# A change to a kernel

A Trainium2 kernel in Tile. Each change is traced through the code before it is run; then its result is given, and at the end why.

## The inputs

From the reference program:

~~~python
D_MODEL = 1024
BATCH = 1
SEQ = 1024
DEPTH = 1
EXPAND = 2
D_MIX = EXPAND * D_MODEL
HEAD_DIM = 64
D_SSD = D_MIX // 2
D_SB = D_MIX - D_SSD
N_SSD_HEADS = D_SSD // HEAD_DIM
N_SB_HEADS = D_SB // HEAD_DIM
SSD_GROUPS = 2
SSD_STATE = 128
CONV_WIDTH = 4
D_CONV = D_SSD + 2 * SSD_GROUPS * SSD_STATE
SSD_CHUNK = 128
SB_BLOCK = 128
D_FF = -(-8 * D_MODEL // (3 * 256)) * 256
N_MOD = 6
EPS = 1e-6
IN_SPLITS = [int(s) for s in np.cumsum([D_SSD, D_CONV, N_SSD_HEADS, D_SB, D_SB])]
D_IN_PROJ = IN_SPLITS[-1] + D_SB
kernel_name = "hymba_ssd_stickbreaking_adaln_block"
_drawn_inputs = setup_inputs
def setup_inputs(seed: int = 0) -> dict:
    key = jax.random.key(seed)
    ks = jax.random.split(key, 24)
    f32 = jnp.float32
    nrm = lambda k, shape, s: jax.random.normal(k, shape, f32) * s
    dt0 = jnp.exp(jax.random.uniform(ks[8], (DEPTH, N_SSD_HEADS), f32,
                                     float(np.log(1e-3)), float(np.log(1e-1))))
    dt_bias = dt0 + jnp.log(-jnp.expm1(-dt0))
    return {
        "x": nrm(ks[0], (BATCH, SEQ, D_MODEL), 1.0),
        "c": nrm(ks[1], (BATCH, D_MODEL), 1.0),
        "w_ada": nrm(ks[2], (DEPTH, D_MODEL, N_MOD * D_MODEL), 0.5 * D_MODEL ** -0.5),
        "b_ada": nrm(ks[3], (DEPTH, N_MOD * D_MODEL), 0.01),
        "norm1_w": 1.0 + nrm(ks[4], (DEPTH, D_MODEL), 0.02),
        "w_in": nrm(ks[5], (DEPTH, D_MODEL, D_IN_PROJ), D_MODEL ** -0.5),
        "conv_w": nrm(ks[6], (DEPTH, CONV_WIDTH, D_CONV), CONV_WIDTH ** -0.5),
        "conv_b": nrm(ks[7], (DEPTH, D_CONV), 0.01),
        "dt_bias": dt_bias,
        "a_log": jnp.log(jax.random.uniform(ks[9], (DEPTH, N_SSD_HEADS), f32, 1.0, 16.0)),
        "d_skip": 1.0 + nrm(ks[10], (DEPTH, N_SSD_HEADS), 0.02),
        "ssd_norm_w": 1.0 + nrm(ks[11], (DEPTH, D_SSD), 0.02),
        "q_norm_w": 1.0 + nrm(ks[12], (DEPTH, HEAD_DIM), 0.02),
        "k_norm_w": 1.0 + nrm(ks[13], (DEPTH, HEAD_DIM), 0.02),
        "w_out": nrm(ks[14], (DEPTH, D_MIX, D_MODEL), D_MIX ** -0.5),
        "norm2_w": 1.0 + nrm(ks[15], (DEPTH, D_MODEL), 0.02),
        "w_gate": nrm(ks[16], (DEPTH, D_MODEL, D_FF), D_MODEL ** -0.5),
        "w_up": nrm(ks[17], (DEPTH, D_MODEL, D_FF), D_MODEL ** -0.5),
        "w_down": nrm(ks[18], (DEPTH, D_FF, D_MODEL), D_FF ** -0.5),
    }
def setup_inputs(seed=0):
    import zlib
    import numpy as np
    out = dict(_drawn_inputs(seed))
    spreads = {}
    factors = {'b_ada': 4.602,
     'norm1_w': 8.0,
     'conv_b': 47.218,
     'd_skip': 64.0,
     'ssd_norm_w': 24.376,
     'q_norm_w': 8.0,
     'k_norm_w': 8.0,
     'norm2_w': 8.0}
    for name, (base, spread) in spreads.items():
        noise = np.random.default_rng([zlib.crc32(name.encode()), seed]).standard_normal(out[name].shape)
        drawn = base * np.exp(spread * noise) if base else spread * noise
        out[name] = __import__('jax').numpy.asarray(drawn.astype(out[name].dtype))
    for name, factor in factors.items():
        out[name] = (out[name] * factor).astype(out[name].dtype)
    return out
~~~

## The kernel

This version passes the check below. Parts that the changes do not touch are left out, as marked.

~~~python
from contextlib import ExitStack
import concourse.bass as bass
import concourse.tile as tile
from concourse import mybir
from concourse.masks import make_identity
F32 = mybir.dt.float32
F32R = mybir.dt.float32r
I32 = mybir.dt.int32
AF = mybir.ActivationFunctionType
ALU = mybir.AluOpType
PSUM = bass.MemoryType.PSUM
DRAM = bass.MemoryType.DRAM
P = 128
S = 1024
D = 1024
KT = D // P
TB = S // P
H = 16
HD = 64
# ... lines 20 to 24 left out
def build(tc, t, dbg=None, stop=None):
    nc = tc.nc
    dbg = dbg or {}
    dma = nc.sync.dma_start
    st = ExitStack()
    def mm(out, lhsT, rhs, start, stop):
        nc.tensor.matmul(out, lhsT, rhs, start=start, stop=stop)
    def mm3(out, sh, sl, mh, ml, start, stop):
        mm(out, sh, mh, start, False)
        mm(out, sh, ml, False, False)
        mm(out, sl, mh, False, stop)
    def f32(ap):
        return ap.bitcast(F32)
    def lo_of(lo, src, hi):
        nc.vector.tensor_tensor(out=lo, in0=src, in1=f32(hi), op=ALU.subtract)
    x_d = t["x"][0]
    w_ada = t["w_ada"][0]
    w_in = t["w_in"][0]
    w_out = t["w_out"][0]
    w_gate, w_up, w_down = t["w_gate"][0], t["w_up"][0], t["w_down"][0]
    def kview(w, c0, n):
        return w[:, c0:c0 + n].rearrange("(k p) c -> p k c", p=P)
    const = st.enter_context(tc.tile_pool(name="const", bufs=1))
# ... lines 48 to 56 stand in the diff
    nc.gpsimd.memset(ones, 1.0)
    tri = const.tile([P, P], F32, name="tri")
    nc.gpsimd.affine_select(out=tri, in_=ones, compare_op=ALU.is_ge, fill=0.0, base=0,
                            pattern=[[1, P]], channel_multiplier=-1)
    sfx = const.tile([P, P], F32, name="sfx")
    nc.gpsimd.affine_select(out=sfx, in_=ones, compare_op=ALU.is_ge, fill=0.0, base=-1,
                            pattern=[[-1, P]], channel_multiplier=1)
    cols0 = const.tile([P, 80], F32, name="cols0")
    cols1 = const.tile([P, 62], F32, name="cols1")
    badaT = cols0[:, 8:56]
    n1T, n2T, ssdnT = cols0[:, 56:64], cols0[:, 64:72], cols0[:, 72:80]
    convw, convb = cols1[:, 0:48], cols1[:, 48:60]
    qnw, knw = cols1[:, 60:61], cols1[:, 61:62]
    cond = const.tile([P, KT], F32, name="cond")
    modT = const.tile([P, 32], F32, name="modT")
    sc2 = const.tile([P, KT], F32, name="sc2")
    sh2 = modT[:, 8:16]
    tiny = st.enter_context(tc.tile_pool(name="tiny", bufs=2))
    def rsqrt(n, src, scale, tag):
        v = tiny.tile([P, n], F32, tag=tag + "v", name="rs_v")
        y = tiny.tile([P, n], F32, tag=tag + "y", name="rs_y")
        u = tiny.tile([P, n], F32, tag=tag + "u", name="rs_u")
        nc.vector.tensor_scalar(out=v, in0=src, scalar1=scale, scalar2=EPS, op0=ALU.mult, op1=ALU.add)
        nc.vector.tensor_scalar(out=y.bitcast(I32), in0=v.bitcast(I32), scalar1=-0.5,
                                scalar2=RSQRT_MAGIC, op0=ALU.mult, op1=ALU.add)
        for _ in range(3):
            nc.vector.tensor_tensor(out=u, in0=y, in1=y, op=ALU.mult)
            nc.vector.scalar_tensor_tensor(out=u, in0=u, scalar=-0.5, in1=v, op0=ALU.mult, op1=ALU.mult)
            nc.vector.scalar_tensor_tensor(out=y, in0=u, scalar=1.5, in1=y, op0=ALU.add, op1=ALU.mult)
        return y
    apool = st.enter_context(tc.tile_pool(name="apool", bufs=16))
    def page(name):
        return apool.tile([P, S], F32R, tag="page", name=name)
    hh = [page(f"hh{k}") for k in range(KT)]
    hl = [page(f"hl{k}") for k in range(KT)]
    xw = ExitStack()
    xwp = xw.enter_context(tc.tile_pool(name="xwp", bufs=3))
    psx = xw.enter_context(tc.tile_pool(name="psx", bufs=4, space=PSUM))
    xw_tiles = {}
    def load_x_weights(g, b):
        fb = [4 * g, 4 * g + 1, 4 * g + 2, 4 * g + 3, 8 + g, 10 + g][b]
        c0 = D + fb * P
        raw = xwp.tile([P, KT, P], F32, tag="xraw", bufs=2, name="xraw")
        hi = xwp.tile([P, KT, P], F32R, tag="xhi", name="xhi")
        lo = xwp.tile([P, KT, P], F32R, tag="xlo", name="xlo")
        dma(out=raw, in_=kview(w_in, c0, P))
        for k2 in range(0, KT, 4):
            s = slice(k2, k2 + 4)
            nc.scalar.copy(hi[:, s], raw[:, s])
            lo_of(lo[:, s], raw[:, s], hi[:, s])
        xw_tiles[g, b] = (hi, lo, fb)
    with tc.tile_pool(name="start", bufs=1) as sp, tc.tile_pool(name="ps0", bufs=1, space=PSUM) as ps0:
        rows0 = sp.tile([80, P], F32, name="rows0")
        dma(out=rows0[0:8, :], in_=t["c"][0].rearrange("(r p) -> r p", p=P))
        dma(out=rows0[8:56, :], in_=t["b_ada"][0].rearrange("(r p) -> r p", p=P))
        dma(out=rows0[56:64, :], in_=t["norm1_w"][0].rearrange("(r p) -> r p", p=P))
        dma(out=rows0[64:72, :], in_=t["norm2_w"][0].rearrange("(r p) -> r p", p=P))
        dma(out=rows0[72:80, :], in_=t["ssd_norm_w"][0].rearrange("(r p) -> r p", p=P))
# ... lines 115 to 127 left out
        dma(out=rows1[0:48, :], in_=t["conv_w"][0].rearrange("j (r p) -> (j r) p", p=P))
        dma(out=rows1[48:60, :], in_=t["conv_b"][0].rearrange("(r p) -> r p", p=P))
# ... lines 130 to 132 left out
        for rows, n, cols in ((rows0, 80, cols0), (rows1, 62, cols1)):
            pt = ps0.tile([P, 512], F32, tag="tr", bufs=2, name="pt")
            nc.tensor.transpose(out=pt[:, :n], in_=rows, identity=ident[:n, :n])
            nc.vector.tensor_copy(cols, pt[:, :n])
        nc.vector.tensor_scalar(out=qnw, in0=qnw, scalar1=HD ** -0.5, scalar2=None, op0=ALU.mult)
        nc.scalar.activation(cond, cols0[:, 0:8], AF.Sigmoid)
        nc.vector.tensor_tensor(out=cond, in0=cond, in1=cols0[:, 0:8], op=ALU.mult)
        ssq = sp.tile([P, TB], F32, name="ssq")
        for i in range(0, TB, 2):
            for ii in (i, i + 1):
                junk = sp.tile([P, D], F32, tag="junk", name="junk")
                nc.scalar.activation(junk, xt[ii], AF.Square, accum_out=ssq[:, ii:ii + 1])
            r = rsqrt(2, ssq[:, i:i + 2], 1.0 / D, "n1")
            for ii in (i, i + 1):
# ... lines 147 to 161 stand in the diff
            nc.vector.scalar_tensor_tensor(out=scc, in0=pc[:, 2:4], scalar=1.0,
                                           in1=badaT[:, 8 + 2 * j:10 + 2 * j], op0=ALU.add, op1=ALU.add)
            nc.vector.tensor_tensor(out=scc, in0=scc, in1=n1T[:, 2 * j:2 * j + 2], op=ALU.mult)
            for kk in range(2):
                k = 2 * j + kk
                for half in range(2):
                    pt = ps0.tile([P, 512], F32, tag="tr", bufs=2, name="pt")
                    for i in range(4):
                        nc.tensor.transpose(out=pt[:, i * P:(i + 1) * P],
                                            in_=xt[4 * half + i][:, k * P:(k + 1) * P], identity=ident)
# ... lines 172 to 178 stand in the diff
            dma(out=dbg["hT"][0, k], in_=f32(hh[k]))
            dma(out=dbg["hT"][1, k], in_=f32(hl[k]))
    if stop == "hT":
        xw.close(); st.close(); return
    def x_matmuls(g, bs):
        res = {}
        for b in bs:
            for half in range(2):
                res[b, half] = psx.tile([P, 512], F32, tag="px", name="px")
        def one(b, half, k):
            hi, lo, _ = xw_tiles[g, b]
            s = slice(half * 512, half * 512 + 512)
# ... lines 191 to 201 left out
    def x_block(g, bs):
        res = x_matmuls(g, bs)
        for b in bs:
            fb = xw_tiles[g, b][2]
            u = xwp.tile([P, S + 3], F32, tag="xu", bufs=2, name="xu")
            nc.gpsimd.memset(u[:, 0:3], 0.0)
            for half in range(2):
                nc.scalar.copy(u[:, 3 + 512 * half:515 + 512 * half], res[b, half])
            v = xwp.tile([P, S], F32, tag="xv", bufs=2, name="xv")
            nc.gpsimd.tensor_scalar(out=v, in0=u[:, 0:S], scalar1=convw[:, fb:fb + 1],
                                    scalar2=convb[:, fb:fb + 1], op0=ALU.mult, op1=ALU.add)
            for j in range(1, 4):
                nc.vector.scalar_tensor_tensor(out=v, in0=u[:, j:j + S], scalar=convw[:, 12 * j + fb:12 * j + fb + 1],
                                               in1=v, op0=ALU.mult, op1=ALU.add)
            sg = xwp.tile([P, S], F32, tag="xsg", bufs=1, name="xsg")
            nc.scalar.activation(sg, v, AF.Sigmoid)
# ... lines 218 to 260 stand in the diff
    dtw = dtt.tile([P, KT, H], F32, name="dtw")
    dma(out=dtw, in_=kview(w_in, 2560, H))
    dtw2 = dtt.tile([P, KT, 2 * H], F32R, name="dtw2")
    nc.scalar.copy(dtw2[:, :, 0:H], dtw)
    lo_of(dtw2[:, :, H:], dtw, dtw2[:, :, 0:H])
    dtu = dtt.tile([2 * H, S], F32, name="dtu")
    for half in range(2):
        s = slice(half * 512, half * 512 + 512)
        pu = ps("pu")
        for k in range(KT):
            mm(pu[0:2 * H, :], dtw2[:, k], hh[k][:, s], k == 0, False)
            mm(pu[0:2 * H, :], dtw2[:, k], hl[k][:, s], False, k == KT - 1)
# ... lines 273 to 280 left out
        dma(out=bc16[:, i], in_=t[n].broadcast_to([P, H]))
# ... lines 282 to 285 left out
        nc.scalar.activation(a, x, AF.Sigmoid, scale=-1.0)
# ... lines 287 to 314 left out
    mm(pcs[:, 0:CH], tri, adt, True, True)
    mm(pcs[:, CH:2 * CH], sfx, adt, True, True)
    mm(pcs[:, 2 * CH:3 * CH], ones, adt, True, True)
    cs = dtp.tile([P, CH], F32, name="cs")
    nc.vector.tensor_copy(cs, pcs[:, 0:CH])
    ex3 = dtp.tile([P, 3 * CH], F32, name="ex3")
    pos_exp(ex3, pcs[:, 0:3 * CH], 3 * CH, "x")
    ecs, edec, etot = ex3[:, 0:CH], ex3[:, CH:2 * CH], ex3[:, 2 * CH:]
    ptc = ps("ptc")
    nc.tensor.transpose(out=ptc[:, 0:CH], in_=cs, identity=ident)
    csT = dtt.tile([P, CH], F32, name="csT")
    nc.scalar.copy(csT, ptc[:, 0:CH])
# ... lines 327 to 333 stand in the diff
        for k in range(KT):
            raw = zp.tile([P, 512], F32, tag="zraw", bufs=3, name="zraw")
            w = zp.tile([P, 2, 512], F32R, tag="zw", bufs=8, name="zw")
            dma(out=raw, in_=w_in[k * P:(k + 1) * P, g * 512:(g + 1) * 512])
            nc.scalar.copy(w[:, 0], raw)
            lo_of(w[:, 1], raw, w[:, 0])
            res.append(w)
        return res
    def h8(ap):
        return ap.rearrange("p (h d) -> p h d", d=HD)
    def hb(col):
        return col.unsqueeze(2).to_broadcast([P, 8, HD])
    def ssd_group(g):
        zw = load_z_weights(g)
        prev = None
        for c in range(TB):
            tok = slice(c * P, (c + 1) * P)
            hc = slice(c * H + g * 8, c * H + g * 8 + 8)
            xc = sq.tile([P, 6, P], F32, tag="xc", bufs=2, name="xc")
            dma(out=xc, in_=xbc_s[g, :, :, tok].rearrange("b p t -> p b t"))
            BT, CT = xc[:, 4], xc[:, 5]
            pt = ps("pt")
            nc.tensor.transpose(out=pt[:, 0:P], in_=BT, identity=ident)
            mm(pt[:, P:2 * P], BT, CT, True, True)
            btok = sq.tile([P, P], F32, tag="btok", name="btok")
            nc.scalar.copy(btok, pt[:, 0:P])
            scT = sq.tile([P, P], F32, tag="scT", name="scT")
            nc.vector.tensor_tensor(out=scT, in0=pt[:, P:2 * P], in1=tri, op=ALU.mult)
            px = ps("px_t")
            for i in range(4):
# ... lines 364 to 370 stand in the diff
            if prev is not None:
                pyo = ps("pyo")
                mm(pyo, CT, prev, True, True)
                yo = sq.tile([P, 512], F32, tag="yo", bufs=1, name="yo")
                nc.vector.tensor_tensor(out=h8(yo), in0=h8(pyo), in1=hb(ecs[:, hc]), op=ALU.mult)
                nc.vector.tensor_tensor(out=yy, in0=yy, in1=yo, op=ALU.add)
            if c + 1 < TB:
                pst = ps("pst")
                mm(pst, btok, xdd, True, True)
                new = sq.tile([P, 512], F32, tag="state", name="state")
                if prev is None:
                    nc.scalar.copy(new, pst)
                else:
                    nc.vector.tensor_tensor(out=h8(new), in0=h8(prev), in1=hb(etot[:, hc]), op=ALU.mult)
                    nc.vector.tensor_tensor(out=new, in0=new, in1=pst, op=ALU.add)
                prev = new
            pyd = ps("pyd")
            for q in range(2):
                seg = sq.tile([P, 4, P], F32, tag="seg", bufs=3, name="seg")
                r0 = (c * H + g * 8 + q * 4) * P
# ... lines 391 to 399 stand in the diff
                    mm(pyd[:, hs], seg[:, i], xdt[:, hs], True, True)
            nc.vector.tensor_tensor(out=yy, in0=yy, in1=pyd, op=ALU.add)
            pz = psx.tile([P, 512], F32, tag="px", name="pz")
            for k in range(KT):
                mm3(pz, hh[k][:, tok], hl[k][:, tok], zw[k][:, 0], zw[k][:, 1], k == 0, k == KT - 1)
            sz = sq.tile([P, 512], F32, tag="sz", bufs=2, name="sz")
# ... lines 406 to 421 stand in the diff
        x_block(1, (b,))
    ssd_group(1)
    if "yssd" in dbg:
        dma(out=dbg["yssd"], in_=yssd_s)
        dma(out=dbg["dt"], in_=dtv)
    ssd.close()
    xw.close()
# ... lines 429 to 467 stand in the diff
                pp = psp.tile([P, 512], F32, tag="pp", name="pp")
# ... lines 469 to 504 stand in the diff
        a = (n // 2 + P - 1) // P * P
        return [(a, n), (0, a)]
    def attention(p):
        for hd in range(2):
            kp = kp_t[p, hd]
            for i in range(4):
                ws = []
# ... lines 512 to 519 stand in the diff
                        pl = psl.tile([P, 512], F32, tag="pl", name="pl")
                        mm(pl[:, 0:c1 - c0], qs_t[p, i][:, hd, 0, qc], kp[:, c0:c1], True, False)
                        mm(pl[:, 0:c1 - c0], qs_t[p, i][:, hd, 1, qc], kp[:, c0:c1], False, True)
                        nc.scalar.activation(pr[:, c0:c1], pl[:, 0:c1 - c0], AF.Sigmoid, scale=-1.0)
                        nc.scalar.activation(be[:, c0:c1], pl[:, 0:c1 - c0], AF.Sigmoid)
                    rev = pr[:, 0:n][:, ::-1]
                    nc.vector.tensor_tensor_scan(out=rev, data0=rev, data1=idz[:, S - n:][:, ::-1], initial=0.0,
                                                 op0=ALU.mult, op1=ALU.max)
                    nc.vector.tensor_tensor(out=be[:, 0:n], in0=be[:, 0:n], in1=pr[:, 1:n + 1], op=ALU.mult)
                    ws.append(be)
                wts = []
                for jp in range(i + 1):
                    pt = pst_.tile([P, 512], F32, tag="pt", name="ptw")
                    for j2 in range(2):
                        js = slice((2 * jp + j2) * P, (2 * jp + j2 + 1) * P)
                        if jp < i or j2 == 0:
                            nc.tensor.transpose(out=pt[:, j2 * 256:j2 * 256 + P], in_=ws[0][:, js], identity=ident)
                            nc.tensor.transpose(out=pt[:, j2 * 256 + P:j2 * 256 + 256], in_=ws[1][:, js], identity=ident)
                        else:
                            nc.tensor.transpose(out=pt[:, 256:384], in_=ws[1][:, js], identity=ident)
                    m = 512 if jp < i else 384
                    wh = ap2.tile([P, 512], F32R, tag="wth", bufs=4, name="wth")
                    wl = ap2.tile([P, 512], F32R, tag="wtl", bufs=4, name="wtl")
                    nc.scalar.copy(wh[:, 0:m], pt[:, 0:m])
                    lo_of(wl[:, 0:m], pt[:, 0:m], wh[:, 0:m])
                    wts.append((wh, wl))
                pa = psa.tile([P, 512], F32, tag="pa", name="pa")
                for j in range(2 * i + 2):
                    sv = v_t[p, j // 2][:, j & 1, hd]
                    wh, wl = wts[j // 2]
                    if j < 2 * i + 1:
                        o, c = pa[:, 0:256], slice((j & 1) * 256, (j & 1) * 256 + 256)
                    else:
# ... lines 553 to 651 stand in the diff
    dma(out=g2b, in_=mod_rows[:, 3 * D:4 * D].broadcast_to([P, D]))
    a_t = {}
    def gate_up(f):
        hi = fp2.tile([P, KT, 2, P], F32R, tag="ghi", name="ghi")
        lo = fp2.tile([P, KT, 2, P], F32R, tag="glo", name="glo")
        for k4 in range(0, KT, 4):
            raw = fp2.tile([P, 4, 2, P], F32, tag="graw", bufs=2, name="graw")
            s = slice(k4, k4 + 4)
            dma(out=raw[:, :, 0], in_=kview(w_gate, f * P, P)[:, s])
            dma(out=raw[:, :, 1], in_=kview(w_up, f * P, P)[:, s])
            nc.scalar.copy(hi[:, s], raw)
            lo_of(lo[:, s], raw, hi[:, s])
        for half in range(2):
            s = slice(half * 512, half * 512 + 512)
            pg = psg.tile([P, 512], F32, tag="gu", name="pg")
# ... lines 667 to 679 left out
    def down(fs, last):
        for ct in range(2):
            cs_ = slice(ct * 512, ct * 512 + 512)
# ... lines 683 to 691 left out
            for i in range(TB):
                po = pso.tile([P, 512], F32, tag="po", name="pdn")
# ... lines 694 to 724 left out
~~~

## The check

Each version is built for the chip and then run in the instruction-level simulator with its race detector on. The run must end, and the outputs must be finite and agree with the reference within bounds. A version can fail by a data race, a semaphore race, a deadlock, NaN or inf, wrong values, a read of memory that it has not written, or a refusal by the build. The simulator fills memory that was never written with NaN and refuses most reads of bytes that still belong to an earlier tile. Tile gives a tile its slot at its first write; tiles of one tag take their slots in the order in which the code first writes them, while other ready work may be reordered; a deadlock over slots is found when the kernel is built.

## Change 1, to the kernel above

~~~diff
--- before.py
+++ after.py
@@ -48,9 +48,9 @@
     dram = st.enter_context(tc.tile_pool(name="dram", bufs=1, space=DRAM))
     xbc_s = dram.tile([NG, 6, P, S], F32, name="xbc_s")
     csT_s = dram.tile([P, P], F32, name="csT_s")
-    yssd_s = dram.tile([D, S], F32, name="yssd_s")
+    yssd_s = dram.tile([TB, P, KT, P], F32, name="yssd_s")
     mod_s = dram.tile([32, P], F32, name="mod_s")
-    ysb_s = dram.tile([D, S], F32, name="ysb_s")
+    ysb_s = dram.tile([TB, 2, 2, HD, KT, P], F32, name="ysb_s")
     ident = const.tile([P, P], F32, name="ident")
     make_identity(nc, ident)
     ones = const.tile([P, P], F32, name="ones")
@@ -147,15 +147,20 @@
                 nc.vector.tensor_scalar(out=xt[ii], in0=xt[ii], scalar1=r[:, ii - i:ii - i + 1],
                                         scalar2=None, op0=ALU.mult)
         for j in range(4):
-            acc = sp.tile([P, 512], F32, tag="acc", bufs=2, name="acc")
             raw = ada_raw[j].rearrange("p k a b -> p k (a b)")
-            nc.vector.tensor_scalar(out=acc, in0=raw[:, 0], scalar1=cond[:, 0:1], scalar2=None, op0=ALU.mult)
-            for k in range(1, KT):
-                nc.vector.scalar_tensor_tensor(out=acc, in0=raw[:, k], scalar=cond[:, k:k + 1], in1=acc,
-                                               op0=ALU.mult, op1=ALU.add)
             pc = ps0.tile([P, 4], F32, tag="pc", bufs=2, name="pc")
-            for i in range(4):
-                mm(pc[:, i:i + 1], acc[:, i * P:(i + 1) * P], ones[:, 0:1], True, True)
+            if j < 2:
+                for i in range(4):
+                    for k in range(KT):
+                        mm(pc[:, i:i + 1], raw[:, k, i * P:(i + 1) * P], cond[:, k:k + 1], k == 0, k == KT - 1)
+            else:
+                acc = sp.tile([P, 512], F32, tag="acc", bufs=2, name="acc")
+                nc.vector.tensor_scalar(out=acc, in0=raw[:, 0], scalar1=cond[:, 0:1], scalar2=None, op0=ALU.mult)
+                for k in range(1, KT):
+                    nc.vector.scalar_tensor_tensor(out=acc, in0=raw[:, k], scalar=cond[:, k:k + 1], in1=acc,
+                                                   op0=ALU.mult, op1=ALU.add)
+                for i in range(4):
+                    mm(pc[:, i:i + 1], acc[:, i * P:(i + 1) * P], ones[:, 0:1], True, True)
             shc = sp.tile([P, 2], F32, tag="shc", bufs=4, name="shc")
             scc = sp.tile([P, 2], F32, tag="scc", bufs=4, name="scc")
             nc.vector.tensor_tensor(out=shc, in0=pc[:, 0:2], in1=badaT[:, 2 * j:2 * j + 2], op=ALU.add)
@@ -172,7 +177,7 @@
                     s = slice(half * 512, half * 512 + 512)
                     hf = sp.tile([P, 512], F32, tag="hf", bufs=3, name="hf")
                     nc.scalar.activation(hf, pt, AF.Identity, scale=scc[:, kk:kk + 1], bias=shc[:, kk:kk + 1])
-                    nc.vector.tensor_copy(hh[k][:, s], hf)
+                    nc.scalar.copy(hh[k][:, s], hf)
                     lo_of(hl[k][:, s], hf, hh[k][:, s])
     if "hT" in dbg:
         for k in range(KT):
@@ -218,43 +223,12 @@
             nc.vector.tensor_tensor(out=v, in0=v, in1=sg, op=ALU.mult)
             dma(out=xbc_s[g, b], in_=v)
     x_block(0, (4, 5))
-    for b in range(4):
-        load_x_weights(0, b)
-        x_block(0, (b,))
-    if "xbc" in dbg:
-        for b in (4, 5, 0, 1, 2, 3):
-            load_x_weights(1, b)
-            x_block(1, (b,))
-        dma(out=dbg["xbc"], in_=xbc_s)
-    if stop == "xbc":
-        xw.close(); st.close(); return
-    with tc.tile_pool(name="adap", bufs=1) as adp, tc.tile_pool(name="psad", bufs=1, space=PSUM) as psad:
-        for j in range(8):
-            c0 = 2 * D + 512 * j
-            acc = adp.tile([P, 512], F32, tag="acc", bufs=2, name="acc")
-            for k in range(KT):
-                raw = adp.tile([P, 512], F32, tag="raw", bufs=8, name="adaraw")
-                dma(out=raw, in_=w_ada[k * P:(k + 1) * P, c0:c0 + 512])
-                if k == 0:
-                    nc.vector.tensor_scalar(out=acc, in0=raw, scalar1=cond[:, 0:1], scalar2=None, op0=ALU.mult)
-                else:
-                    nc.vector.scalar_tensor_tensor(out=acc, in0=raw, scalar=cond[:, k:k + 1], in1=acc,
-                                                   op0=ALU.mult, op1=ALU.add)
-            pc = psad.tile([P, 4], F32, tag="pc", bufs=2, name="pc")
-            for i in range(4):
-                mm(pc[:, i:i + 1], acc[:, i * P:(i + 1) * P], ones[:, 0:1], True, True)
-            nc.vector.tensor_tensor(out=modT[:, 4 * j:4 * j + 4], in0=pc, in1=badaT[:, 16 + 4 * j:20 + 4 * j], op=ALU.add)
-        nc.vector.scalar_tensor_tensor(out=sc2, in0=modT[:, 16:24], scalar=1.0, in1=n2T, op0=ALU.add, op1=ALU.mult)
-        pg = psad.tile([P, P], F32, tag="pg", name="pgt")
-        nc.tensor.transpose(out=pg[0:32, :], in_=modT, identity=ident)
-        gT = adp.tile([32, P], F32, name="gT")
-        nc.vector.tensor_copy(gT, pg[0:32, :])
-        dma(out=mod_s, in_=gT)
     ssd = ExitStack()
+    zp = ssd.enter_context(tc.tile_pool(name="zp", bufs=1))
     dtp = ssd.enter_context(tc.tile_pool(name="dtp", bufs=1))
     dtx = ExitStack()
     dtt = dtx.enter_context(tc.tile_pool(name="dtt", bufs=1))
-    pss = ssd.enter_context(tc.tile_pool(name="pss", bufs=4, space=PSUM))
+    pss = ssd.enter_context(tc.tile_pool(name="pss", bufs=4, space=PSUM, reuse_waits="tile"))
     CH = TB * H
     def ps(name):
         return pss.tile([P, 512], F32, tag="ps", name=name)
@@ -327,7 +301,38 @@
     dma(out=csT_s, in_=csT)
     csT_rows = csT_s.rearrange("(o r) l -> o (r l)", o=1)
     dtx.close()
-    zp = ssd.enter_context(tc.tile_pool(name="zp", bufs=1))
+    for b in range(4):
+        load_x_weights(0, b)
+        x_block(0, (b,))
+    if "xbc" in dbg:
+        for b in (4, 5, 0, 1, 2, 3):
+            load_x_weights(1, b)
+            x_block(1, (b,))
+        dma(out=dbg["xbc"], in_=xbc_s)
+    if stop == "xbc":
+        ssd.close(); xw.close(); st.close(); return
+    with tc.tile_pool(name="adap", bufs=1, reuse_waits="tile") as adp:
+        for j in range(8):
+            c0 = 2 * D + 512 * j
+            acc = adp.tile([P, 512], F32, tag="acc", bufs=2, name="acc")
+            for k in range(KT):
+                raw = adp.tile([P, 512], F32, tag="raw", bufs=8, name="adaraw")
+                dma(out=raw, in_=w_ada[k * P:(k + 1) * P, c0:c0 + 512])
+                if k == 0:
+                    nc.vector.tensor_scalar(out=acc, in0=raw, scalar1=cond[:, 0:1], scalar2=None, op0=ALU.mult)
+                else:
+                    nc.vector.scalar_tensor_tensor(out=acc, in0=raw, scalar=cond[:, k:k + 1], in1=acc,
+                                                   op0=ALU.mult, op1=ALU.add)
+            pc = ps("pc_")[:, 0:4]
+            for i in range(4):
+                mm(pc[:, i:i + 1], acc[:, i * P:(i + 1) * P], ones[:, 0:1], True, True)
+            nc.vector.tensor_tensor(out=modT[:, 4 * j:4 * j + 4], in0=pc, in1=badaT[:, 16 + 4 * j:20 + 4 * j], op=ALU.add)
+        nc.vector.scalar_tensor_tensor(out=sc2, in0=modT[:, 16:24], scalar=1.0, in1=n2T, op0=ALU.add, op1=ALU.mult)
+        pg = ps("pgt")[:, 0:P]
+        nc.tensor.transpose(out=pg[0:32, :], in_=modT, identity=ident)
+        gT = adp.tile([32, P], F32, name="gT")
+        nc.vector.tensor_copy(gT, pg[0:32, :])
+        dma(out=mod_s, in_=gT)
     sq = ssd.enter_context(tc.tile_pool(name="sq", bufs=2, reuse_waits="tile"))
     def load_z_weights(g):
         res = []
@@ -364,7 +369,7 @@
                 nc.tensor.transpose(out=px[:, i * P:(i + 1) * P], in_=xc[:, i], identity=ident)
             xdt = sq.tile([P, 512], F32, tag="xdt", name="xdt")
             nc.vector.tensor_tensor(out=h8(xdt), in0=h8(px), in1=hb(dtv[:, hc]), op=ALU.mult)
-            yy = sq.tile([P, 512], F32, tag="yy", name="yy")
+            yy = sq.tile([P, 512], F32, tag="yy", bufs=4, name="yy")
             nc.vector.tensor_tensor(out=h8(yy), in0=h8(px), in1=hb(dskip[:, g * 8:g * 8 + 8]), op=ALU.mult)
             xdd = sq.tile([P, 512], F32, tag="xdd", bufs=1, name="xdd")
             nc.vector.tensor_tensor(out=h8(xdd), in0=h8(xdt), in1=hb(edec[:, hc]), op=ALU.mult)
@@ -391,9 +396,8 @@
                 dma(out=seg.rearrange("p h l -> p (h l)"), in_=csT_rows[:, r0:r0 + 4 * P].broadcast_to([P, 4 * P]))
                 for i in range(4):
                     col = c * H + g * 8 + q * 4 + i
-                    nc.vector.tensor_scalar(out=seg[:, i], in0=seg[:, i], scalar1=cs[:, col:col + 1],
-                                            scalar2=0.0, op0=ALU.subtract, op1=ALU.min)
-                nc.scalar.activation(seg, seg, AF.Exp)
+                    nc.scalar.activation(seg[:, i], seg[:, i], AF.Relu, scale=-1.0, bias=cs[:, col:col + 1])
+                nc.scalar.activation(seg, seg, AF.Exp, scale=-1.0)
                 nc.vector.tensor_tensor(out=seg, in0=seg, in1=scT.unsqueeze(1).to_broadcast([P, 4, P]), op=ALU.mult)
                 for i in range(4):
                     hs = slice((q * 4 + i) * HD, (q * 4 + i + 1) * HD)
@@ -406,16 +410,23 @@
             nc.scalar.activation(sz, pz, AF.Sigmoid)
             nc.vector.tensor_tensor(out=sz, in0=sz, in1=pz, op=ALU.mult)
             nc.vector.tensor_tensor(out=yy, in0=yy, in1=sz, op=ALU.mult)
-            ssq = tiny.tile([P, 1], F32, tag="yssq", name="yssq")
-            nc.scalar.activation(sz, yy, AF.Square, accum_out=ssq)
-            r = rsqrt(1, ssq, 1.0 / 512, "yn")
-            nc.vector.tensor_scalar(out=yy, in0=yy, scalar1=r, scalar2=None, op0=ALU.mult)
-            pyt = ps("pyt")
-            for i in range(4):
-                nc.tensor.transpose(out=pyt[:, i * P:(i + 1) * P], in_=yy[:, i * P:(i + 1) * P], identity=ident)
-            yt = sq.tile([P, 4, P], F32, tag="yt", bufs=2, name="yt")
-            nc.scalar.copy(yt.rearrange("p a b -> p (a b)"), pyt)
-            dma(out=yssd_s.rearrange("(b p) t -> p b t", p=P)[:, 4 * g:4 * g + 4, tok], in_=yt)
+            if c % 2 == 0:
+                ssq = tiny.tile([P, 2], F32, tag="yssq", name="yssq")
+                ys = []
+            nc.scalar.activation(sz, yy, AF.Square, accum_out=ssq[:, c % 2:c % 2 + 1])
+            ys.append(yy)
+            if c % 2 == 0:
+                continue
+            r = rsqrt(2, ssq, 1.0 / 512, "yn")
+            for cc in range(2):
+                y = ys[cc]
+                nc.scalar.activation(y, y, AF.Copy, scale=r[:, cc:cc + 1])
+                pyt = ps("pyt")
+                for i in range(4):
+                    nc.tensor.transpose(out=pyt[:, i * P:(i + 1) * P], in_=y[:, i * P:(i + 1) * P], identity=ident)
+                yt = sq.tile([P, 4, P], F32, tag="yt", bufs=2, name="yt")
+                nc.scalar.copy(yt.rearrange("p a b -> p (a b)"), pyt)
+                dma(out=yssd_s[c - 1 + cc, :, 4 * g:4 * g + 4], in_=yt)
     ssd_group(0)
     for b in (4, 5, 0, 1, 2, 3):
         load_x_weights(1, b)
@@ -429,39 +440,41 @@
     if stop == "yssd":
         st.close(); return
     at = ExitStack()
-    ap1 = at.enter_context(tc.tile_pool(name="ap1", bufs=1, reuse_waits="tile"))
-    ap2 = at.enter_context(tc.tile_pool(name="ap2", bufs=2, reuse_waits="tile"))
-    psp = at.enter_context(tc.tile_pool(name="psp", bufs=2, space=PSUM, reuse_waits="tile"))
-    psl = at.enter_context(tc.tile_pool(name="psl", bufs=2, space=PSUM, reuse_waits="tile"))
-    pst_ = at.enter_context(tc.tile_pool(name="pst", bufs=2, space=PSUM, reuse_waits="tile"))
-    psq = at.enter_context(tc.tile_pool(name="psq", bufs=1, space=PSUM, reuse_waits="tile"))
-    psa = at.enter_context(tc.tile_pool(name="psa", bufs=1, space=PSUM, reuse_waits="tile"))
+    def apool_(name, bufs=1, **kw):
+        return at.enter_context(tc.tile_pool(name=name, bufs=bufs, reuse_waits="tile", **kw))
+    apw, apq, ap1, ap2 = apool_("apw"), apool_("apq"), apool_("ap1"), apool_("ap2")
+    psp = apool_("psp", 2, space=PSUM)
+    psq = apool_("psq", 1, space=PSUM)
+    psl = apool_("psl", 2, space=PSUM)
+    pst_ = apool_("pst", 2, space=PSUM)
+    psa = apool_("psa", 1, space=PSUM)
     NP = H // 2
     NQS = 5
+    qs_tiles = [apq.tile([P, 2, 2, 256], F32R, name=f"qs{i}") for i in range(NQS)]
+    for q in qs_tiles:
+        nc.gpsimd.memset(f32(q)[64:128, 0, 1], 0.0)
+        nc.gpsimd.memset(f32(q)[0:64, 1, 1], 0.0)
     idz = ap1.tile([P, S], F32, name="idz")
     nc.gpsimd.memset(idz[:, 0:S - P], 0.0)
     nc.gpsimd.tensor_copy(idz[:, S - P:], ident)
-    qs_tiles = [ap1.tile([P, 2, 2, 256], F32R, name=f"qs{i}") for i in range(NQS)]
-    for q in qs_tiles:
-        nc.gpsimd.memset(f32(q)[64:128, 0, 1], 0.0)
-        nc.gpsimd.memset(f32(q)[0:64, 1, 1], 0.0)
     w_pages, kp_t, qs_t, v_t = {}, {}, {}, {}
     def qkv_weights(p):
         for k in range(KT):
-            raw = ap2.tile([P, 3, P], F32, tag="wraw", bufs=3, name="wraw")
-            w = ap2.tile([P, 2, 3 * P], F32R, tag="wp", bufs=10, name="wp")
+            raw = apw.tile([P, 3, P], F32, tag="wraw", bufs=3, name="wraw")
+            w = apw.tile([P, 2, 3 * P], F32R, tag="wp", bufs=10, name="wp")
             src = w_in[k * P:(k + 1) * P, 2576:5648].rearrange("p (a c) -> p a c", c=D)[:, :, p * P:(p + 1) * P]
             dma(out=raw, in_=src)
             rf = raw.rearrange("p a c -> p (a c)")
-            nc.scalar.copy(w[:, 0], rf)
+            nc.gpsimd.tensor_scalar(out=w[:, 0], in0=rf, scalar1=1.0, scalar2=0.0, op0=ALU.mult, op1=ALU.add)
             lo_of(w[:, 1], rf, w[:, 0])
             w_pages[p, k] = w
-    def qkv(p):
+    def qkv(p, early):
+        hp = (lambda: tc.high_priority(offset=early)) if early else ExitStack
         for hd in range(2):
-            kp_t[p, hd] = ap2.tile([P, S], F32R, tag="kp", bufs=4, name="kp")
+            kp_t[p, hd] = apq.tile([P, S], F32R, tag="kp", bufs=4, name="kp")
         for u in range(4):
-            raw = ap2.tile([P, 2, 256], F32, tag="qkraw", name="qkraw")
-            vt = ap2.tile([P, 2, 2, P], F32R, tag="vt", bufs=5, name="vt")
+            raw = apq.tile([P, 2, 384], F32, tag="qkraw", bufs=3, name="qkraw")
+            vt = apq.tile([P, 2, 2, P], F32R, tag="vt", bufs=5, name="vt")
             v_t[p, u] = vt
             for t2 in range(2):
                 tok = slice((2 * u + t2) * P, (2 * u + t2 + 1) * P)
@@ -469,36 +482,45 @@
                 for k in range(KT):
                     w = w_pages[p, k]
                     mm3(pp[:, 0:384], hh[k][:, tok], hl[k][:, tok], w[:, 0], w[:, 1], k == 0, k == KT - 1)
-                nc.scalar.copy(raw[:, t2], pp[:, 0:256])
-                pv = pp[:, 256:384].rearrange("p (h d) -> p h d", d=HD)
-                nc.scalar.copy(vt[:, t2, :, 0:HD], pv)
-                nc.vector.tensor_tensor(out=vt[:, t2, :, HD:], in0=pv, in1=f32(vt)[:, t2, :, 0:HD], op=ALU.subtract)
-            r8 = raw.rearrange("p t (a d) -> p (t a) d", d=HD)
-            sqv = ap2.tile([P, 8, HD], F32, tag="sqv", bufs=1, name="sqv")
-            nc.scalar.activation(sqv, r8, AF.Square)
-            red = tiny.tile([P, 8], F32, tag="qkred", name="qkred")
-            nc.vector.tensor_reduce(out=red, in_=sqv, op=ALU.add, axis=mybir.AxisListType.X)
-            r = rsqrt(8, red, 1.0 / HD, "qk")
-            nc.vector.tensor_tensor(out=r8, in0=r8, in1=r.unsqueeze(2).to_broadcast([P, 8, HD]), op=ALU.mult)
+                with hp():
+                    nc.scalar.copy(raw[:, t2], pp[:, 0:384])
+            with hp():
+                rv = raw[:, :, 256:384].rearrange("p t (h d) -> p t h d", d=HD)
+                for t2 in range(2):
+                    nc.gpsimd.tensor_scalar(out=vt[:, t2, :, 0:HD], in0=rv[:, t2], scalar1=1.0, scalar2=0.0,
+                                            op0=ALU.mult, op1=ALU.add)
+                    nc.vector.tensor_tensor(out=vt[:, t2, :, HD:], in0=rv[:, t2], in1=f32(vt)[:, t2, :, 0:HD],
+                                            op=ALU.subtract)
+                r4 = raw[:, :, 0:256].rearrange("p t (a d) -> p t a d", d=HD)
+                sqv = apq.tile([P, 2, 4, HD], F32, tag="sqv", bufs=1, name="sqv")
+                nc.scalar.activation(sqv.rearrange("p t a d -> p t (a d)"), raw[:, :, 0:256], AF.Square)
+                red = tiny.tile([P, 8], F32, tag="qkred", name="qkred")
+                nc.vector.tensor_reduce(out=red, in_=sqv.rearrange("p t a d -> p (t a) d"), op=ALU.add,
+                                        axis=mybir.AxisListType.X)
+                r = rsqrt(8, red, 1.0 / HD, "qk").rearrange("p (t a) -> p t a", a=4)
+                for t2 in range(2):
+                    nc.vector.tensor_tensor(out=r4[:, t2], in0=r4[:, t2],
+                                            in1=r[:, t2].unsqueeze(2).to_broadcast([P, 4, HD]), op=ALU.mult)
             pq = psq.tile([P, 512], F32, tag="pq", name="pq")
-            for i in range(2):
-                for t2 in range(2):
-                    nc.tensor.transpose(out=pq[:, (2 * i + t2) * P:(2 * i + t2 + 1) * P],
-                                        in_=raw[:, t2, i * P:(i + 1) * P], identity=ident)
             qs = qs_tiles[(4 * p + u) % NQS]
             qs_t[p, u] = qs
             tok = slice(u * 256, u * 256 + 256)
-            for hd in range(2):
-                own = slice(hd * HD, hd * HD + HD)
-                oth = slice(HD - hd * HD, 2 * HD - hd * HD)
-                kp = kp_t[p, hd]
-                nc.scalar.activation(qs[own, hd, 0], pq[own, 0:256], AF.Copy, scale=qnw[own])
-                nc.scalar.activation(kp[own, tok], pq[own, 256:512], AF.Copy, scale=knw[own])
-                nc.scalar.activation(qs[oth, hd, 0], pq[own, 0:256], AF.Copy, scale=qnw[own])
-                nc.vector.scalar_tensor_tensor(out=qs[own, hd, 1], in0=pq[own, 0:256], scalar=qnw[own],
-                                               in1=f32(qs)[own, hd, 0], op0=ALU.mult, op1=ALU.subtract)
-                nc.vector.scalar_tensor_tensor(out=kp[oth, tok], in0=pq[own, 256:512], scalar=knw[own],
-                                               in1=f32(kp)[own, tok], op0=ALU.mult, op1=ALU.subtract)
+            with hp():
+                for i in range(2):
+                    for t2 in range(2):
+                        nc.tensor.transpose(out=pq[:, (2 * i + t2) * P:(2 * i + t2 + 1) * P],
+                                            in_=raw[:, t2, i * P:(i + 1) * P], identity=ident)
+                for hd in range(2):
+                    own = slice(hd * HD, hd * HD + HD)
+                    oth = slice(HD - hd * HD, 2 * HD - hd * HD)
+                    kp = kp_t[p, hd]
+                    nc.scalar.activation(qs[own, hd, 0], pq[own, 0:256], AF.Copy, scale=qnw[own])
+                    nc.scalar.activation(kp[own, tok], pq[own, 256:512], AF.Copy, scale=knw[own])
+                    nc.scalar.activation(qs[oth, hd, 0], pq[own, 0:256], AF.Copy, scale=qnw[own])
+                    nc.vector.scalar_tensor_tensor(out=qs[own, hd, 1], in0=pq[own, 0:256], scalar=qnw[own],
+                                                   in1=f32(qs)[own, hd, 0], op0=ALU.mult, op1=ALU.subtract)
+                    nc.vector.scalar_tensor_tensor(out=kp[oth, tok], in0=pq[own, 256:512], scalar=knw[own],
+                                                   in1=f32(kp)[own, tok], op0=ALU.mult, op1=ALU.subtract)
     def chunks(n):
         if n <= 512:
             return [(0, n)]
@@ -512,8 +534,9 @@
                 for qb in (2 * i, 2 * i + 1):
                     n = (qb + 1) * P
                     big = "b" if n > 512 else "s"
-                    be = ap2.tile([P, 1024 if big == "b" else 512], F32, tag="be" + big, name="be")
-                    pr = ap2.tile([P, 1028 if big == "b" else 516], F32, tag="pr" + big, name="pr")
+                    m = 1024 if big == "b" else 512
+                    bp = ap2.tile([P, 2 * m + 4], F32, tag="bp" + big, name="bp")
+                    be, pr = bp[:, 0:m], bp[:, m:]
                     nc.gpsimd.memset(pr[:, n:n + 1], 0.0)
                     qc = slice((qb & 1) * P, (qb & 1) * P + P)
                     for c0, c1 in chunks(n):
@@ -553,99 +576,101 @@
                         o, c = pa[:, P:256], slice(256, 384)
                     mm(o, sv, wh[:, c], j == 0, False)
                     mm(o, sv, wl[:, c], False, j == 2 * i + 1)
-                yt = ap2.tile([HD, 256], F32, tag="yth", name="yth")
-                y2 = ap2.tile([HD, 256], F32, tag="yt2", name="yt2")
-                nc.scalar.copy(yt, pa[HD:P, 0:256])
-                nc.vector.tensor_tensor(out=y2, in0=pa[0:HD, 0:256], in1=yt, op=ALU.add)
-                dma(out=ysb_s[(2 * p + hd) * HD:(2 * p + hd + 1) * HD, i * 256:(i + 1) * 256], in_=y2)
+                yt = ap2.tile([P, 2, P], F32, tag="yth", bufs=3, name="yth")
+                nc.scalar.copy(yt.rearrange("p a b -> p (a b)"), pa[:, 0:256])
+                dma(out=ysb_s[2 * i:2 * i + 2, hd].rearrange("t v d k c -> (v d) t k c")[:, :, p], in_=yt)
     qkv_weights(0)
-    qkv(0)
+    qkv(0, 0)
     for p in range(NP):
         if p + 1 < NP:
             qkv_weights(p + 1)
+        p0 = tc.cur_priority
         attention(p)
         if p + 1 < NP:
-            qkv(p + 1)
+            qkv(p + 1, tc.cur_priority - p0)
     if "ysb" in dbg:
         dma(out=dbg["ysb"], in_=ysb_s)
     at.close()
     if stop == "ysb":
         st.close(); return
-    x1p = st.enter_context(tc.tile_pool(name="x1p", bufs=1, reuse_waits="tile"))
     psg = st.enter_context(tc.tile_pool(name="psg", bufs=4, space=PSUM, reuse_waits="tile"))
     pso = st.enter_context(tc.tile_pool(name="pso", bufs=2, space=PSUM, reuse_waits="tile"))
     psr = st.enter_context(tc.tile_pool(name="psr", bufs=2, space=PSUM, reuse_waits="tile"))
+    x1p = st.enter_context(tc.tile_pool(name="x1p", bufs=1, side="right", reuse_waits="tile"))
     ou = ExitStack()
     opp = ou.enter_context(tc.tile_pool(name="opp", bufs=2, reuse_waits="tile"))
     mod_rows = mod_s.rearrange("(o r) p -> o (r p)", o=1)
     x1 = [x1p.tile([P, D], F32, name=f"x1_{i}") for i in range(TB)]
+    g1b = opp.tile([P, D], F32, bufs=1, name="g1b")
+    def out_weights(part, tiles):
+        res = {}
+        for ct in range(2):
+            for k in range(KT):
+                raw = opp.tile([P, 512], F32, tag="oraw", bufs=2, name="oraw")
+                w = tiles(f"ow{part}{ct}{k}")
+                dma(out=raw, in_=w_out[part * D + k * P:part * D + (k + 1) * P, ct * 512:ct * 512 + 512])
+                if part == 0:
+                    nc.scalar.activation(w[:, 0:512], raw, AF.Copy, scale=ssdnT[:, k:k + 1])
+                    nc.vector.scalar_tensor_tensor(out=w[:, 512:], in0=raw, scalar=ssdnT[:, k:k + 1],
+                                                   in1=f32(w)[:, 0:512], op0=ALU.mult, op1=ALU.subtract)
+                else:
+                    nc.scalar.copy(w[:, 0:512], raw)
+                    lo_of(w[:, 512:], raw, w[:, 0:512])
+                res[ct, k] = w
+        return res
+    def out_part(part, i, w):
+        raw = opp.tile([P, KT, P], F32, tag="yraw", bufs=1, name="yraw")
+        hi = opp.tile([P, KT, P], F32R, tag="yhi", name="yhi")
+        lo = opp.tile([P, KT, P], F32R, tag="ylo", name="ylo")
+        if part == 0:
+            dma(out=raw, in_=yssd_s[i])
+            nc.scalar.copy(hi, raw)
+            lo_of(lo, raw, hi)
+        else:
+            for hd in range(2):
+                dma(out=raw[hd * HD:hd * HD + HD], in_=ysb_s[i, hd, 0])
+            rb = opp.tile([P, KT, P], F32, tag="hn", bufs=1, name="rb")
+            for hd in range(2):
+                dma(out=rb[hd * HD:hd * HD + HD], in_=ysb_s[i, hd, 1])
+            nc.vector.tensor_tensor(out=raw, in0=raw, in1=rb, op=ALU.add)
+            nc.scalar.copy(hi, raw)
+            lo_of(lo, raw, hi)
+        for ct in range(2):
+            cs_ = slice(ct * 512, ct * 512 + 512)
+            po = pso.tile([P, 512], F32, tag="po", name="po")
+            for k in range(KT):
+                mm3(po, hi[:, k], lo[:, k], w[ct, k][:, 0:512], w[ct, k][:, 512:], k == 0, k == KT - 1)
+            tmp = opp.tile([P, 512], F32, tag="otmp", bufs=1, name="otmp")
+            nc.vector.tensor_tensor(out=tmp, in0=po, in1=g1b[:, cs_], op=ALU.mult)
+            nc.vector.tensor_tensor(out=x1[i][:, cs_], in0=x1[i][:, cs_], in1=tmp, op=ALU.add)
+    wa = out_weights(0, page)
+    dma(out=g1b, in_=mod_rows[:, 0:D].broadcast_to([P, D]))
     for i in range(TB):
         dma(out=x1[i], in_=x_d[i * P:(i + 1) * P, :])
-    g1b = opp.tile([P, D], F32, bufs=1, name="g1b")
-    dma(out=g1b, in_=mod_rows[:, 0:D].broadcast_to([P, D]))
-    def load_y(src, pages):
-        hi, lo = pages
-        for k in range(KT):
-            for half in range(2):
-                s = slice(half * 512, half * 512 + 512)
-                raw = opp.tile([P, 512], F32, tag="oraw", bufs=3, name="yraw")
-                dma(out=raw, in_=src[k * P:(k + 1) * P, s])
-                nc.scalar.copy(hi[k][:, s], raw)
-                lo_of(lo[k][:, s], raw, hi[k][:, s])
-    def out_part(part, hi, lo):
-        for ct in range(2):
-            cs_ = slice(ct * 512, ct * 512 + 512)
-            wp = []
-            for k in range(KT):
-                raw = opp.tile([P, 512], F32, tag="oraw", bufs=3, name="oraw")
-                w = opp.tile([P, 2, 512], F32R, tag="ow", bufs=8, name="ow")
-                dma(out=raw, in_=w_out[part * D + k * P:part * D + (k + 1) * P, cs_])
-                if part == 0:
-                    nc.scalar.activation(w[:, 0], raw, AF.Copy, scale=ssdnT[:, k:k + 1])
-                    nc.vector.scalar_tensor_tensor(out=w[:, 1], in0=raw, scalar=ssdnT[:, k:k + 1], in1=f32(w)[:, 0],
-                                                   op0=ALU.mult, op1=ALU.subtract)
-                else:
-                    nc.scalar.copy(w[:, 0], raw)
-                    lo_of(w[:, 1], raw, w[:, 0])
-                wp.append(w)
-            for i in range(TB):
-                po = pso.tile([P, 512], F32, tag="po", name="po")
-                tok = slice(i * P, (i + 1) * P)
-                for k in range(KT):
-                    mm3(po, hi[k][:, tok], lo[k][:, tok], wp[k][:, 0], wp[k][:, 1], k == 0, k == KT - 1)
-                tmp = opp.tile([P, 512], F32, tag="otmp", bufs=1, name="otmp")
-                nc.vector.tensor_tensor(out=tmp, in0=po, in1=g1b[:, cs_], op=ALU.mult)
-                nc.vector.tensor_tensor(out=x1[i][:, cs_], in0=x1[i][:, cs_], in1=tmp, op=ALU.add)
-    ya = ([page(f"yah{k}") for k in range(KT)], [page(f"yal{k}") for k in range(KT)])
-    load_y(yssd_s, ya)
-    out_part(0, *ya)
-    yb = tuple([opp.tile([P, S], F32R, bufs=1, name=f"yb{v}{k}") for k in range(KT)] for v in "hl")
-    load_y(ysb_s, yb)
-    out_part(1, *yb)
-    ou.close()
-    ff = ExitStack()
-    fp = ff.enter_context(tc.tile_pool(name="fp", bufs=2, reuse_waits="tile"))
+    for i in range(TB):
+        out_part(0, i, wa)
+    wb = out_weights(1, lambda n: opp.tile([P, S], F32R, bufs=1, name=n))
     h2h = [page(f"h2h{k}") for k in range(KT)]
     h2l = [page(f"h2l{k}") for k in range(KT)]
-    for half in range(2):
-        hn = []
-        for i in range(4 * half, 4 * half + 4):
-            h = fp.tile([P, D], F32, tag="hn", bufs=4, name="hn")
-            ssq = tiny.tile([P, 1], F32, tag="n2ssq", name="n2ssq")
-            nc.scalar.activation(h, x1[i], AF.Square, accum_out=ssq)
-            r = rsqrt(1, ssq, 1.0 / D, "n2")
-            nc.vector.tensor_scalar(out=h, in0=x1[i], scalar1=r, scalar2=None, op0=ALU.mult)
-            hn.append(h)
-        s = slice(half * 512, half * 512 + 512)
-        for k in range(KT):
+    for i in range(TB):
+        out_part(1, i, wb)
+        tok = slice(i * P, (i + 1) * P)
+        h = opp.tile([P, D], F32, tag="hn", bufs=1, name="hn")
+        ssq = tiny.tile([P, 1], F32, tag="n2ssq", name="n2ssq")
+        nc.scalar.activation(h, x1[i], AF.Square, accum_out=ssq)
+        r = rsqrt(1, ssq, 1.0 / D, "n2")
+        nc.vector.tensor_scalar(out=h, in0=x1[i], scalar1=r, scalar2=None, op0=ALU.mult)
+        for k4 in range(0, KT, 4):
             pt = psr.tile([P, 512], F32, tag="pr", name="pt2")
-            for i in range(4):
-                nc.tensor.transpose(out=pt[:, i * P:(i + 1) * P], in_=hn[i][:, k * P:(k + 1) * P], identity=ident)
-            hf = fp.tile([P, 512], F32, tag="hf2", bufs=2, name="hf2")
-            nc.scalar.activation(hf, pt, AF.Identity, scale=sc2[:, k:k + 1], bias=sh2[:, k:k + 1])
-            nc.vector.tensor_copy(h2h[k][:, s], hf)
-            lo_of(h2l[k][:, s], hf, h2h[k][:, s])
-    ff.close()
+            for k in range(k4, k4 + 4):
+                nc.tensor.transpose(out=pt[:, (k - k4) * P:(k - k4 + 1) * P], in_=h[:, k * P:(k + 1) * P], identity=ident)
+            for k in range(k4, k4 + 4):
+                hf = opp.tile([P, P], F32, tag="hf2", bufs=3, name="hf2")
+                nc.scalar.activation(hf, pt[:, (k - k4) * P:(k - k4 + 1) * P], AF.Identity, scale=sc2[:, k:k + 1],
+                                     bias=sh2[:, k:k + 1])
+                nc.vector.tensor_copy(h2h[k][:, tok], hf)
+                lo_of(h2l[k][:, tok], hf, h2h[k][:, tok])
+    ou.close()
     ff2 = ExitStack()
     fp2 = ff2.enter_context(tc.tile_pool(name="fp2", bufs=2, reuse_waits="tile"))
     g2b = fp2.tile([P, D], F32, bufs=1, name="g2b")
~~~

### Trace

1. Hunks, in order.
 - DRAM: `yssd_s` becomes [TB, P, KT, P]; `ysb_s` becomes [TB, 2, 2, HD, KT, P].
 - Start: for `j < 2`, `pc` comes from 32 small matmuls on `raw` and `cond`; `hh` is now rounded by ScalarE.
 - The dt section moves ahead of group 0's blocks 0..3. `zp` opens before `dtp`. The ada part borrows `pss` banks, and `psad` is gone.
 - `yy` gets 4 slots. The seg exponent moves to ScalarE. Normalisation runs over pairs of `c`.
 - Attention: pools are split, GpSimd makes the hi parts, `raw` widens to 384, priority blocks appear, `be` and `pr` share tile `bp`, and `yt` is [P, 2, P].
 - Output: weights live in pages, the token loop is outermost, and norm2 is fused in; `x1p` goes on the right side.

2. `pc` groups. For i=0, k=0..7, start is true at k=0 and stop at k=7, into column 0; then i=1. Does the start for column 1 damage column 0? The Trainium skill's PSUM page says that the first matmul of a group clears bits over the bank, not data, and group 0 has already ended. lhsT [128,128] and rhs `cond` [128,1] contract over the same 128 rows as the old weighted sum. `cond` is written before the loop. The allocation of `ada_raw` is not printed; VectorE reads it beside fp32 tiles.

3. PSUM counts. Start: `psx` 4, `tr` 2, `pc` 2, total 8. SSD: `psx` 4 and `pss` 4, total 8, with the ada part inside `pss`. Attention: 2+1+2+2+1 = 8. Output: 4+2+2 = 8. All fit.

4. Moved dt section. It reads `hh`, `hl`, `tri`, `sfx`, `ones` and `w_in`, all ready after the start part. `x_block` uses `xwp`, `psx`, const columns, `hh` and `hl`, and stores to `xbc_s`. `ps("pc_")[:, 0:4]` is a view of a 512-column bank, sliced again as [:, i:i+1]. `modT` and `sc2` are complete before `pgt` and the later output part.

5. Space in SSD, bytes per partition. apool 65536, const 2816, tiny about 960, xwp 53312 (`xu` padded to 4128 twice), zp 38912, sq 6144+1024+1024+4096+8192+2048+2048+4096+6144+4096+4096 = 43008. The sum is 204544, leaving about 8,300 of about 212,800 for `dtp`. Its visible parts are `cs` 512 and `ex3` 1536; the rest is in left-out lines.

6. Seg. Old: exp(min(seg - cs, 0)). New: relu(-seg + cs), then exp(-that). Since min(a, 0) = -relu(-a), the two are equal. `cs[:, col:col + 1]` is a [128,1] bias, legal on ScalarE.

7. Paired norm. c=0: `ssq` is made, column 0 written, `ys=[yy0]`, and the trip continues. c=1: column 1 written, rsqrt over 2 columns, then cc=0 stores to block 0 and cc=1 to block 1. c=7 stores blocks 6 and 7; TB=8 is even, so nothing is left over. Could two held `yy` tiles starve the next pair? Four slots hold two pairs, and c=2 needs slot 2. `continue` comes after `prev = new`, so the state carries over. At the Square, `sz` is only scratch.

8. `yssd_s` layout. `yt[p, i, t]` goes to block c, partition p, k=4g+i. The reader takes `yssd_s[i]` as [P, KT, P] with contraction tile k and weight rows `k * P`. These match, with the scale `ssdnT[:, k:k+1]`.

9. Space in attention. Base 65536+2816+960 = 69312. apw: 3*1536 + 10*3072 = 35328. apq: qs 20480, kp 16384, qkraw 9216, vt 10240, sqv 2048, sum 58368. ap1: 4096. ap2: `bpb` 2*8224 = 16448, `bps` 2*4128 = 8256, wth and wtl 16384, yth 3072, sum 44160. Total 211264 against about 208 KiB (224 KiB less 16 KiB), so about 1,500 bytes remain. It fits, narrowly; `dtp`, `zp` and `sq` are closed by then.

10. `bp`. n=1024: m=1024, `pr` spans 1024..2051, 1028 columns, and `pr[:, 1:n+1]` ends inside. n=128: m=512, 516 columns. Every byte read is written by the sigmoid chunks or the memset at column n. `be` and `pr` ranges are disjoint.

11. GpSimd operands. `w[:, 0]` from `rf` and `vt[..., 0:HD]` from `rv` are SBUF on both sides; the values now reach `raw` first through `nc.scalar.copy(raw[:, t2], pp[:, 0:384])`. Does x*1+0 into F32R round as the copy did? The Trainium skill does not say. If it does, hi plus lo is as before; an unrounded hi would leave lo zero and cost precision. This remains a residual risk.

12. qk shapes. `r4[:, t2]` is [P,4,64]; `r` viewed as [P,2,4] follows the reduce order (t a). The transposes read columns 0:128 (q) and 128:256 (k), as before.

13. Priority blocks. Copies of `qkv(p+1)` may run ahead of `attention(p)`. vt has 5 slots: (p+1, 0) takes the free one, (p+1, 1) needs (p, 0), which attention(p) reads to its end. Can that block attention? Attention uses none of pp, pq or qkraw, so it can always advance; the later copies are simply not ready. For `qs`, index (4p+u)%5 gives 0..3 for p=0, then 4,0,1,2; overwrites of 0 carry a WAR dependency on its readers. kp has 4 slots for two pairs. At p=0 `hp` is `ExitStack`, a no-op context.

14. `ysb_s`. pa rows 0:64 come from hi v and 64:128 from lo v, matching (v d). Columns 0:256 are two token blocks, [2i:2i+2]. Pair p is k, and head hd lands at partitions hd*64. The reader loads v=0 into `raw`, v=1 into `rb` and adds them on equal partitions. NP=8=KT, so all bytes are written; the last trip p=7, i=3 covers blocks 6 and 7.

15. Output part. Pages: 16 slots hold `hh`/`hl`, then `wa`, then `h2h`/`h2l`, whose first writes follow part 0 in code. Part 1 weights have own slots, 65536 bytes. Does single slot `hn` make a cycle? Order: rb(0), h(0), rb(1); h(0) ends at its transposes, which go to `psr`, and the page slots of the later copies are those that part 0's matmuls free. rb(1)'s DMA waits behind that on sync, and nothing in h(0) needs a later DMA. Total 69312+32768+101888 = 203968. fits.

16. Fused norm2. `h` for token block i is transposed in two banks of four, and k uses `sc2[:, k]`; `h2h[k][:, tok]` is filled for i=0..7. `x1[i]` is complete after both ct of part 1.

17. Weighing. No certain fault was found. The riskiest new access is early `qs`/`vt` writing beside attention; the slot and WAR dependencies of `qs_tiles[(4 * p + u) % NQS]` and `bufs=5` close it. The narrow space sum and GpSimd's F32R rounding are what could still refuse or spoil it. The forecast is a pass.

Verdict before the run: it passes the check (chance of passing: 83 in 100).

### Result

The version deadlocked.

~~~text
DeadlockException: Deadlock detected!
Tile bp_4046 (needed by I-4047, InstMemset from kernel.py::540) is waiting for a slot of tag 'bpb' of pool 'ap2' (bufs=1); all of that tag's slots are held by bp_4032.
Tile bp_3994 (needed by I-3995, InstMemset from kernel.py::540) is waiting for a slot of tag 'bps' of pool 'ap2' (bufs=1); all of that tag's slots are held by bp_3985.
Tile pl_4053 (needed by I-4054, InstMatmult from kernel.py::31) is waiting for a slot of tag 'pl' (without tag= or offset=, a tile's tag is its name) of pool 'psl' (bufs=2); all of that tag's slots are held by pl_3996, pl_4048.
Tile ptw_4060 (needed by I-4061, InstMatmult from kernel.py::559) is waiting for a slot of tag 'pt' of pool 'pst' (bufs=2); all of that tag's slots are held by ptw_4003, ptw_4012.
Tile vt_4515 (needed by I-4568, InstTensorScalarPtr from kernel.py::490) is waiting for a slot of tag 'vt' (without tag= or offset=, a tile's tag is its name) of pool 'apq' (bufs=5); all of that tag's slots are held by vt_3540, vt_3633, vt_3726, vt_3819, vt_4422.
Tile pq_4685 (needed by I-4686, InstMatmult from kernel.py::511) is waiting for a slot of tag 'pq' (without tag= or offset=, a tile's tag is its name) of pool 'psq' (bufs=1); all of that tag's slots are held by pq_4592.
Tile qkraw_5303 (needed by I-5330, InstTensorCopy from kernel.py::486) is waiting for a slot of tag 'qkraw' (without tag= or offset=, a tile's tag is its name) of pool 'apq' (bufs=3); all of that tag's slots are held by qkraw_4514, qkraw_4607, qkraw_4700.
Tile wp_5686 (needed by I-5688, InstTensorScalarPtr from kernel.py::468) is waiting for a slot of tag 'wp' (without tag= or offset=, a tile's tag is its name) of pool 'apw' (bufs=10); all of that tag's slots are held by wp_4794, wp_4799, wp_4804, wp_4809, wp_4814, wp_4819, wp_4824, wp_4829, wp_5676, wp_5681.
[cut]
~~~

## Trying a fix

The message gives tags 'bpb' and 'bps' bufs=1: bp_4046 waits on bp_4032, bp_3994 on bp_3985. The change opens `ap2` by `apool_("ap2")`, whose default is `bufs=1`; before, `ap2` had 2, and the `bp` line names no count. For i=1, `ws` is bp_3985 and bp_3994. In ptw_4003 the transposes alternate `ws[0]`, `ws[1]`, `ws[0]`, `ws[1]` in queue order. The third still needs bp_3985, the second needs bp_3994, which needs that slot. At i=0 the only `ws[0]` transpose comes first, so one slot suffices. The printed pl, ptw and vt waits follow; the list is cut. Repair needs two slots per tag; every other `ap2` tag, and every repeated `apw` or `apq` tag, names its count, so the `bp` line is enough.

~~~diff
--- before.py
+++ after.py
@@ -536,5 +536,5 @@
                     big = "b" if n > 512 else "s"
                     m = 1024 if big == "b" else 512
-                    bp = ap2.tile([P, 2 * m + 4], F32, tag="bp" + big, name="bp")
+                    bp = ap2.tile([P, 2 * m + 4], F32, tag="bp" + big, bufs=2, name="bp")
                     be, pr = bp[:, 0:m], bp[:, m:]
                     nc.gpsimd.memset(pr[:, n:n + 1], 0.0)
~~~

Both members of `ws` now have slots, so each row of transposes can finish and free the pair. The second slots add 8224 + 4128 bytes, giving 211264 of about 212,800 in attention, as step 9 already counted: narrow, but it fits. The vt, pq and qkraw waits should clear as attention advances, since attention takes none of their banks. GpSimd's F32R rounding and the later output part were hidden by the deadlock and remain the risks. Chance of passing: 87 in 100.

The patched version passed the check.

The run bears out the cause and shows that the space suffices; GpSimd's F32R writes and the output part passed with it. One reason given before the run was loose: `vt` and `qkraw` lie in SBUF, not in banks, and `attention(p)` does read the `vt` tiles of its pair. Those waits clear because attention takes no new slot of `vt`, `pq` or `qkraw`, and its last reads free the older `vt` tiles and let the `qs` tiles be overwritten. It was not run on a chip.

The patch cures the fault, adds no order and keeps the whole change. It gives up 12352 bytes per partition, leaving about 1,500 of about 212,800 by step 9's count. `apool_("ap2", 2)` was another place to mend it.

## Why change 1 failed

The deciding rule is that a slot stays held until its tile's last access, so a tag needs as many slots as the code must keep alive together. It comes from Tile's slot allocation and from the message.

Before the change, `be` and `pr` were separate tiles, and each of their tags had the two slots of `ap2`'s own `bufs=2`. Both members of `ws` could therefore be written before either was released.

On a chip. The build stops while the instructions are being ordered, so no program exists and nothing reaches a chip.

The trace in hindsight. Step 9 went wrong: "`bpb` 2*8224 = 16448, `bps` 2*4128 = 8256". It kept the old count of two without reading the default of `apool_`. The failing version's total is 211264 - 8224 - 4128 = 198912 bytes; the trace's 211264 is that of the patched version.

Step 10 checked `bp`'s columns but never how many `bp` tiles live at once. Step 13 then claimed "Attention uses none of pp, pq or qkraw, so it can always advance". The premise holds and the conclusion does not, because attention's own tag `bps` stops it. Setting `ws.append(be)`, two per i, against one slot, and the transposes of i=1 in their code order, would have shown the stop before the run.

Step 17 therefore closed on `qs` and `vt`, where the fault was not. Its doubt about GpSimd's F32R writes is not the reported fault; the patched version keeps those lines and passed.

To carry over. When a change rewrites how pools are opened or merges tags, recompute each tag's slot count, from its own `bufs` or else from the pool's, and compare it with the most tiles of that tag that the order of the accesses forces to be alive at once.
